# A change to a kernel

A Trainium2 kernel in raw Bass. Each change is traced through the code before it is run; then its result is given, and at the end why.

## The inputs

From the reference program:

~~~python
D_MODEL = 1024
BATCH = 1
SEQ = 256
DEPTH = 1
CHUNK = 64
Q_BLOCK = 128
EPS = 1e-6
FOX_HEADS = 4
FOX_DIM = 128
GDN_HEADS = 4
GDN_DK = 128
GDN_DV = 128
GDN_CONV = 4
SB_HEADS = 4
SB_DIM = 128
MEM_TOKENS = 256
MEM_HEADS = 4
MEM_DIM = 128
D_FF = 2816
FFN_CONV = 3
N_BRANCH = 3
FOX_W = FOX_HEADS * FOX_DIM
GDN_KW = GDN_HEADS * GDN_DK
GDN_VW = GDN_HEADS * GDN_DV
SB_W = SB_HEADS * SB_DIM
MEM_W = MEM_HEADS * MEM_DIM
IN_SPLITS = (
    FOX_W, FOX_W, FOX_W, FOX_HEADS,
    GDN_KW, GDN_KW, GDN_VW, GDN_HEADS, GDN_HEADS, GDN_VW,
    SB_W, SB_W, SB_W,
    N_BRANCH * D_MODEL,
)
N_IN = sum(IN_SPLITS)
RET_WIDTH = D_MODEL // 2
RET_HEADS = 4
RET_HEAD_DIM = RET_WIDTH // RET_HEADS
CONV_WIDTH = D_MODEL - RET_WIDTH
CONV_GROUPS = 8
CONV_K = 3
MIX_WIDTH = RET_WIDTH + CONV_WIDTH
IN_COLS = 4 * RET_WIDTH + 3 * CONV_WIDTH
CHUNK_2 = 128
ROPE_BASE = 10000.0
N_GROUPS = 8
EXPERTS_PER_GROUP = 8
N_EXPERTS = N_GROUPS * EXPERTS_PER_GROUP
TOP_K = 2
MOE_BLOCK = 128
def setup_inputs(seed=0):
    out = dict(first_inputs(seed))
    for name, value in second_inputs(seed + 1).items():
        if name != "x":
            out[name + "_2"] = value
    return out
def setup_inputs(seed=0):
    import zlib
    import numpy as np
    out = dict(_drawn_inputs(seed))
    spreads = {}
    factors = {'fox_qnorm': 5.192,
     'fox_knorm': 7.632,
     'gdn_onorm': 3.56,
     'gate_bias': 8.0,
     'norm_xq': 8.0,
     'norm_mem': 8.0,
     'mq_norm': 8.0,
     'mk_norm': 8.0,
     'ffn_conv_b': 4.565,
     'ret_gn_w_2': 5.577,
     'norm2_w_2': 3.207,
     'router_g_b_2': 8.0,
     'router_e_b_2': 8.0,
     'final_norm_w_2': 2.845}
    for name, (base, spread) in spreads.items():
        noise = np.random.default_rng([zlib.crc32(name.encode()), seed]).standard_normal(out[name].shape)
        drawn = base * np.exp(spread * noise) if base else spread * noise
        out[name] = __import__('jax').numpy.asarray(drawn.astype(out[name].dtype))
    for name, factor in factors.items():
        out[name] = (out[name] * factor).astype(out[name].dtype)
    return out
~~~

## The kernel

This version passes the check below. Parts that the changes do not touch are left out, as marked.

~~~python
from contextlib import ExitStack
import numpy as np
import concourse.bass as bass
from concourse import mybir
ALU = mybir.AluOpType
ACT = mybir.ActivationFunctionType
F32 = mybir.dt.float32
I32 = mybir.dt.int32
BF16 = mybir.dt.bfloat16
F32R = mybir.dt.float32r
AX = mybir.AxisListType.X
P = 128
T = 256
TT = T // P
D = 1024
DC = D // P
# ... lines 17 to 44 left out
C2, NC2 = columns(("rot", P), ("cosq", T), ("sinq", T), ("cosk", T), ("sink", T), ("decay", H * 384))
SM, NSM = columns(("norm_mix", DC), ("norm_xq", DC), ("norm_mem", DC), ("norm_ffn", DC), ("norm1", DC),
# ... lines 47 to 58 left out
def program(nc, c1_in, c2_in, sm_in, rb_in, x_in, mem_in, dense_in, rows_w_in, router_w_in, experts_in, out):
    with ExitStack() as ctx:
        sems = {}
        def sem(name):
            if name not in sems:
                sems[name] = ctx.enter_context(nc.semaphore(name))
            return sems[name]
# ... lines 66 to 71 left out
        def half(v, w=T):
            return v.rearrange("p (a b) -> p a b", b=w)
        def placed(name, at, shape, dtype=F32):
            assert at + int(np.prod(shape)) <= WORDS, (name, at, shape)
            t = nc.alloc_sbuf_tensor_at(name, [P, *shape], dtype, offset=arena_at + 4 * at)
            return t[(slice(None),) * (1 + len(shape))]
        def rounded(name, at, *shape):
            return placed(name, at, shape, F32R)
        def carve(stage, at, *parts):
            tensors = {}
            for name, *shape in parts:
                tensors[name] = placed(f"{stage}_{name}", at, shape)
                at += int(np.prod(shape))
            return tensors, at
        A, FREE = carve("a", 0, ("gdn_qk", H, 2, T), ("gdn_v", H, T), ("kd", 2 * H, 2, P), ("k_in", 2 * H, P),
                        ("k_tail", 2 * H, P), ("eg", H, T))
        RING = FREE
        raw = carve("w", RING, ("raw", RAW, UNIT))[0]["raw"]
        w_low = rounded("w_low", RING, RAW, UNIT)
        w_high = rounded("w_high", RING + RAW * UNIT, HIGH, UNIT)
        RINGS_END = RING + (RAW + HIGH) * UNIT
        assert RINGS_END == 6 * SLOT, RINGS_END
        B, LATE = carve("all", RINGS_END, ("c1", NC1), ("sm", NSM), ("rb", 72), ("x", DC, T), ("h", DC, T), ("h_lo", DC, T),
                        ("sq", DC, T))
        c1, sm, rb, x, h, sq = (B[k] for k in ("c1", "sm", "rb", "x", "h", "sq"))
        H_AT = LATE - 3 * DC * T
        h_high, h_low = rounded("h_high", H_AT, DC, T), rounded("h_low", H_AT + DC * T, DC, T)
        AB, _ = carve("a", LATE, ("t", 2 * H, P), ("u", 2 * H, P), ("fox_q", H, T), ("fox_k", H, T), ("fox_v", TT, 512),
# ... lines 100 to 102 left out
        A["tmp"] = carve("a", _ - DC * ROWS_W, ("tmp", 512))[0]["tmp"]
        A["h"] = carve("a", LATE, ("h", DC, T))[0]["h"]
        A["lm"], A["xx"] = (half(sq[:, 4 * i:4 * i + 4, :].rearrange("p a b -> p (a b)"), P) for i in range(2))
        A["gsb"] = half(sq[:, 4:8, :].rearrange("p a b -> p (a b)"), 512)
        A["tmp2"] = carve("a", LATE, ("tmp2", 4, 512))[0]["tmp2"]
        W4 = H * T
        ya = rounded("ya_high", LATE + 2 * W4, H, T), rounded("ya_low", LATE + 3 * W4, H, T)
        yc = rounded("yc_high", LATE + 5 * W4, H, T), rounded("yc_low", LATE + 6 * W4, H, T)
        yb = rounded("yb_high", LATE + 9 * W4, H, T), rounded("yb_low", LATE + 8 * W4, H, T)
        A["mixed"] = carve("a", 0, ("mixed", DC, T))[0]["mixed"]
        mixed = rounded("mixed_high", 3 * W4, DC, T), rounded("mixed_low", 5 * W4, DC, T)
        M, _ = carve("m", LATE, ("mem", DC, T), ("hm_hi", DC, T), ("hm_lo", DC, T), ("q", H, T), ("k", H, T), ("v", TT, 512),
# ... lines 115 to 126 stand in the diff
                     ("scat", T), ("count", 80))
        X["zero"] = placed("x_zero", X_END, (512,), BF16)
        X_END += 256
        X["router_w"] = carve("x", RINGS_END + -(-C1["levels"].start // 8) * 8, ("router_w", DC, 72))[0]["router_w"]
# ... lines 131 to 134 left out
        def S_(name, i=0, base=0, rows=P):
            c = SM[name].start + i
            return sm[base:base + rows, c:c + 1]
        ident = C("ident")
        class Banks:
# ... lines 140 to 153 left out
            def wait(self, eng, unit):
                n = self.units[unit]
                eng.wait_ge(*self.full(unit))
                return psum[:, self.banks[n % len(self.banks)], :]
            def release(self, eng, unit):
                eng.sem_inc(sem(f"{self.name}_empty{self.units[unit] % len(self.banks)}"), 1)
            def emptied(self, ins, unit):
                ins.then_inc(sem(f"{self.name}_empty{self.units[unit] % len(self.banks)}"), 1)
        proj = Banks("proj", (0, 1, 2, 3))
        aux = Banks("aux", (4, 5, 6, 7))
        GU_BANK = (6, 4)
        E_W, E_END = carve("e", 0, *((f"{nm}{b}", *shape) for b in range(2)
                                 for nm, shape in (("gu", (DC, 2, 512)), ("dn", (4, D)))))
        assert E_END == RINGS_END
        E_W["gu2"] = carve("e", X_END, ("gu2", DC, 2, 512))[0]["gu2"]
        E_W["dn2"] = carve("e", H_AT + DC * T, ("dn2", 4, D))[0]["dn2"]
# ... lines 170 to 181 left out
            return w_high[:, ORDER[name] % HIGH, :]
        def low(name):
            return w_low[:, place(name), :]
        NORMS = ("mix", "mem", "xq", "ffn", "n1", "n2", "final")
# ... lines 186 to 192 stand in the diff
        def _(pe):
            mm = nc.tensor.matmul
            def parts(name, kc):
                pe.wait_ge(sem("w_low"), ORDER[name] + 1)
                return [v.rearrange("p (k n) -> p k n", k=kc) for v in (high(name), low(name))]
            def product(ps, w, src, start, stop, **kw):
                mm(ps, w[0], src[0], start=start, stop=False, **kw)
                mm(ps, w[0], src[1], start=False, stop=False, **kw)
                return mm(ps, w[1], src[0], start=False, stop=stop, **kw)
            def chunk_of(pair, *at):
                return [v[(slice(None), *at)] for v in pair]
# ... lines 204 to 209 stand in the diff
                    pe.wait_ge(sem(ready[0]), seen[0])
            def unit(name, src=HI, ready=None, order=range(DC)):
                w, seen = parts(name, DC), [0]
                ps = half(proj.fill(pe, name))
                for i in range(2):
                    for k in order:
                        chunk_ready(ready, k, seen)
                        last = product(ps[:, i, :], chunk_of(w, k, slice(i * P, (i + 1) * P)), chunk_of(src, k, slice(None)),
                                       k == order[0], k == order[-1])
                proj.filled(last, name)
                done[name] = proj.full(name)
            def unit_tok(name, src=HI):
                w = parts(name, DC)
                ps = half(proj.fill(pe, name))
                for t in range(TT):
                    for k in range(DC):
                        last = product(ps[:, t, :], chunk_of(src, k, slice(t * P, (t + 1) * P)), chunk_of(w, k, slice(None)),
# ... lines 227 to 229 left out
            def unit_o(tile, u, src, ready):
                name = f"{tile}_{u // 2}"
                w, seen = parts(name, H), [0]
                ps = half(proj.fill(pe, f"{tile}{u}"))
                for i in range(2):
                    n = 2 * (u % 2) + i
                    for k in range(H):
                        chunk_ready((ready, lambda k: k + 1) if u == 0 else None, k, seen)
                        last = product(ps[:, i, :], chunk_of(w, k, slice(n * P, (n + 1) * P)), chunk_of(src, k, slice(None)),
# ... lines 239 to 241 left out
            def mean_square(name, first=0, last=DC):
                ps = aux.fill(pe, f"ms_{name}") if first == 0 else psum[:, 4 + aux.units[f"ms_{name}"] % 4, :]
                for k in range(first, last):
                    pe.wait_ge(sem("squares"), quarter(name, k // 2))
                    ins = mm(ps[:, 0:T], C("inv1024"), sq[:, k, :], start=(k == 0), stop=(k == DC - 1))
                if last == DC:
                    aux.filled(ins, f"ms_{name}")
            def head_sums(name, ready, src, width, weights="inv128", heads=range(H)):
                for hd in heads:
                    ps = aux.fill(pe, f"{name}{hd}")
                    pe.wait_ge(sem(ready), hd + 1)
                    aux.filled(mm(ps[:, 0:width], C(weights, n=P), src(hd), start=True, stop=True), f"{name}{hd}")
            pe.wait_ge(sem("consts_loaded"), 32)
            mean_square("mix")
            unit("gq0", HI, split_input("mix")); unit("gq1")
# ... lines 257 to 287 left out
            for t in range(TT):
                for nm, src, ready in (("k", lambda hd: A["gdn_qk"][:, hd, 1, t * P:(t + 1) * P], "gdn_k"),
                                       ("v", lambda hd: A["gdn_v"][:, hd, t * P:(t + 1) * P], "gdn_v")):
                    pe.wait_ge(sem(ready), H)
# ... lines 292 to 324 left out
            def pv(name, hd, ready, pt, v):
                ps = aux.fill(pe, f"{name}{hd}")
                pe.wait_ge(sem(ready), hd + 1)
# ... lines 328 to 444 left out
            def branch(b, src, ready, steps):
# ... lines 446 to 450 left out
                for hf in range(2):
# ... lines 452 to 454 left out
                    for p in range(2):
                        o_unit(b, hf, p, src, ready)
# ... lines 457 to 469 left out
            mean_square("mem")
            unit("out10", mixed); unit("out11", mixed)
            unit("mk0", hm, split_input("mem"))
            mean_square("xq")
            unit("mk1", hm)
            unit("mq0", HI, split_input("xq"))
# ... lines 476 to 504 left out
            for hd in range(H):
                mem_turn(hd)
                if hd + 2 < H:
                    mem_scores(hd + 2)
# ... lines 509 to 528 stand in the diff
                ends = j == FC // 2 - 1
                steps = [(c, n) for c in range(2) for n in range(DC)]
                for c, n in sorted(steps, key=lambda step: step[1] // 2) if ends else steps:
                    if n == 0:
                        pe.wait_ge(sem("ffn_act"), 2 * j + c + 1)
                    last = product(down_ps[n // 2][:, n % 2, :], chunk_of(w, c, slice(n * P, (n + 1) * P)),
                                   chunk_of((act_high, act_low), (2 * j + c) % 4, slice(None)),
                                   j == 0 and c == 0 and n % 2 == 0, ends and c == 1, skip_group_check=True)
                    if ends and c == 1 and n % 2:
                        aux.filled(last, f"down{n // 2}")
# ... lines 539 to 552 stand in the diff
                for q in range(2):
                    ps = half(aux.fill(pe, f"rot_{nm}{q}"))
                    pe.wait_ge(sem(f"raw_{nm}"), q + 1)
# ... lines 556 to 563 stand in the diff
                pe.wait_ge(sem("ret_q"), hd // 2 + 1)
                pe.wait_ge(sem("ret_k"), hd // 2 + 1)
                q, k = R["q"][:, hd, :], R["k"][:, hd, :]
                mm(ps[:, 0:T], k[:, 0:P], q, start=True, stop=True)
                aux.filled(mm(ps[:, T:384], k[:, P:T], q[:, P:T], start=True, stop=True), f"rs{hd}")
# ... lines 569 to 571 left out
            pv("ro", 0, "ret_p", R["pt"], R["v"]); pv("ro", 1, "ret_p", R["pt"], R["v"])
            ret_scores(2); ret_scores(3)
            unit("gc21")
            pv("ro", 2, "ret_p", R["pt"], R["v"]); pv("ro", 3, "ret_p", R["pt"], R["v"])
            unit("u20")
            head_sums("rm", "ret_o", lambda hd: R["qraw"][:, hd, :], T)
# ... lines 578 to 584 left out
            mean_square("n2", 0, 4)
            unit("o211", cat)
            mean_square("n2", 4)
# ... lines 588 to 667 left out
            for k in range(DC):
                pe.wait_ge(sem("squares"), quarter("final", k // 2))
# ... lines 670 to 672 left out
        def _(act):
            chain = [0]
            ac = nc.scalar.activation
            def link(ins):
                chain[0] += 1
                ins.then_inc(sem("act_chain"), 1)
                act.wait_ge(sem("act_chain"), chain[0])
# ... lines 680 to 684 left out
            def root(unit, out, n=T):
# ... lines 686 to 688 left out
                aux.release(act, unit)
                act.sem_inc(sem("root_ready"), 1)
            def squares(name, src, ready, counts=(1, 2, 3, 4)):
                for q in range(DC // 2):
                    act.wait_ge(sem(ready), counts[q])
                    ac(sq[:, 2 * q:2 * q + 2, :], src[:, 2 * q:2 * q + 2, :], ACT.Square).then_inc(sem("squares"), 1)
            def high_parts(name, src, dst):
# ... lines 696 to 701 stand in the diff
                    w = UNITS[w_next[0]]
                    act.wait_ge(*loaded(w))
                    if w_next[0] >= HIGH:
                        act.wait_ge(*done[UNITS[w_next[0] - HIGH]])
                    ac(high(w), raw[:, place(w), :], ACT.Copy).then_inc(sem("w_high"), 1)
# ... lines 707 to 715 left out
            cv = lambda ch, tap: S_("gdn_conv", 4 * ch + tap)
            def conv_dst(ch):
                return A["gdn_qk"][:, ch % H, ch // H, :] if ch < 2 * H else A["gdn_v"][:, ch % H, :]
            for nm, first in (("gq", 0), ("gk", H), ("gv", 2 * H)):
                for u in range(2):
                    ps = half(proj.wait(act, f"{nm}{u}"))
                    for i in range(2):
                        ch = first + 2 * u + i
                        last = ac(conv_dst(ch), ps[:, i, :], ACT.Copy, scale=cv(ch, 3))
# ... lines 725 to 728 left out
            ac(rw[0:H, 4, :], ps[0:H, 0:T], ACT.Abs, bias=S_("rows", 0, 0, H))
            ac(rw[64:64 + H, 4, :], ps[64:64 + H, 0:T], ACT.Abs, bias=S_("rows", 2, 64, H))
            link(ac(rw[32:32 + H, 2, :], ps[32:32 + H, 0:T], ACT.Sigmoid))
            ac(rw[0:H, 4, :], rw[0:H, 4, :], ACT.Exp, scale=-1.0)
            ac(A["st"][64:64 + H, 30:31], S_("rows", 1, 64, H), ACT.Exp)
            link(ac(rw[64:64 + H, 4, :], rw[64:64 + H, 4, :], ACT.Exp, scale=-1.0))
# ... lines 735 to 789 left out
            def sb_evac(u):
# ... lines 791 to 798 left out
                act.sem_inc(sem(f"sb_{nm[1]}"), 1)
# ... lines 800 to 802 left out
            for t in range(TT):
                ps = aux.wait(act, f"turn_k{t}")
                for hd in range(H):
                    un = t * H + hd
                    ac(A["k_in"][:, un, :], ps[:, hd * P:(hd + 1) * P], ACT.Copy, scale=A["tok"][:, t, 16 + hd:17 + hd])
                    last = ac(A["k_tail"][:, un, :], ps[:, hd * P:(hd + 1) * P], ACT.Copy,
                              scale=A["tok"][:, t, 4 + hd:5 + hd])
                aux.emptied(last, f"turn_k{t}")
                ps = aux.wait(act, f"turn_v{t}")
                for hd in range(H):
                    un = t * H + hd
                    last = ac(A["v_in"][:, un, :], ps[:, hd * P:(hd + 1) * P], ACT.Copy,
                              scale=A["tok"][:, t, 8 + hd:9 + hd])
# ... lines 816 to 818 left out
            def solve_evac(lv, t):
                ps = aux.wait(act, f"x{lv}{t}")
                for hd in range(H):
                    un = t * H + hd
                    last = ac(A["xx"][:, un, :], ps[:, hd * P:(hd + 1) * P], ACT.Copy,
                              scale=A["tok"][:, t, 8 + hd:9 + hd])
                link(last)
                aux.release(act, f"x{lv}{t}")
                act.sem_inc(sem("gdn_xx"), 1)
# ... lines 828 to 835 left out
            def turned(name, hd, buf, n, done):
# ... lines 837 to 839 left out
                act.sem_inc(sem(done), 1)
# ... lines 841 to 859 left out
            for t in range(TT):
# ... lines 861 to 864 left out
                act.sem_inc(sem("gdn_w"), 1)
# ... lines 866 to 879 left out
            def gates(b, hf, p):
# ... lines 881 to 892 left out
                act.sem_inc(sem("gate"), 1)
# ... lines 894 to 925 left out
            def mem_keys(u):
                ps = proj.wait(act, f"mk{u}")
                ac(M["sq"][:, 2 * u:2 * u + 2, :], half(ps), ACT.Square)
                link(ac(M["k"][:, 2 * u:2 * u + 2, :], half(ps), ACT.Copy))
                proj.release(act, f"mk{u}")
                act.sem_inc(sem("mem_sq_k"), 2)
# ... lines 932 to 939 left out
            for u in range(2):
                ps = proj.wait(act, f"mq{u}")
                ac(M["sq_q"][:, 2 * u:2 * u + 2, :], half(ps), ACT.Square)
                link(ac(M["q"][:, 2 * u:2 * u + 2, :], half(ps), ACT.Copy))
                proj.release(act, f"mq{u}")
                act.sem_inc(sem("mem_sq_q"), 2)
                ahead(f"mq{u}")
            def mem_values(u):
                ps = half(proj.wait(act, f"mv{u}"))
                proj.emptied(ac(M["v"][:, :, u * 256:(u + 1) * 256], ps, ACT.Copy), f"mv{u}")
# ... lines 950 to 956 left out
            def mem_exp(hd):
# ... lines 958 to 964 left out
                aux.release(act, f"mS{hd}")
                act.sem_inc(sem("mem_exp"), 1)
# ... lines 967 to 970 left out
            for hd in range(H):
                turned("mpt", hd, M["pt"], 512, "mem_pT")
                if hd + 2 < H:
                    mem_exp(hd + 2)
# ... lines 975 to 980 stand in the diff
            high_parts("ffn", M["mem"], h_high)
            ahead("mo_1")
# ... lines 983 to 989 stand in the diff
                    ch = g * FC + c
                    last = ac(F["y"][:, c % 3, g, :], ps[:, g, :], ACT.Identity, bias=S_("ffn_b", ch),
                              scale=S_("ffn_conv", 3 * ch + 2))
                last.then_inc(sem("ffn_tap"), 1)
                ahead(f"U{c}")
            def silu(c):
                act.wait_ge(sem("ffn_conv"), c + 1)
                ac(F["sa"][:, c % 3, :], F["y"][:, c % 3, 0, :], ACT.Silu).then_inc(sem("ffn_silu"), 1)
            for c in range(FC + 1):
                if c < FC:
                    tap(c)
                if c:
# ... lines 1002 to 1007 stand in the diff
            high_parts("n1", R["cat"], h_high)
            ahead(f"D{FC // 2 - 1}")
            for nm in ("q", "k"):
                for u in range(2):
                    ps = proj.wait(act, f"{nm}2{u}")
                    link(ac(R[f"{nm}raw"][:, 2 * u:2 * u + 2, :], half(ps), ACT.Copy))
                    proj.release(act, f"{nm}2{u}")
                    ahead(f"{nm}2{u}")
                    act.sem_inc(sem(f"raw_{nm}"), 1)
            for u in range(2):
                ps = half(proj.wait(act, f"v2{u}"))
                link(ac(R["v"][:, :, u * 256:(u + 1) * 256], ps, ACT.Copy))
                proj.release(act, f"v2{u}")
                act.sem_inc(sem("ret_v"), 1)
                ahead(f"v2{u}")
            def ret_out(hd):
# ... lines 1024 to 1026 left out
                link(ac(R["qraw"][:, hd, :], ps[:, 0:T], ACT.Copy))
                aux.release(act, f"ro{hd}")
                act.sem_inc(sem("ret_o"), 1)
            for u in range(2):
                ps = proj.wait(act, f"gc2{u}")
                link(ac(R["gc"][:, 2 * u:2 * u + 2, :], half(ps), ACT.Copy))
                proj.release(act, f"gc2{u}")
                act.sem_inc(sem("conv_gc"), 1)
# ... lines 1035 to 1041 left out
            for hd in range(H):
                act.wait_ge(sem("ret_d"), hd + 1)
                if hd == 0:
                    act.wait_ge(sem("normed"), chunks("n1"))
                ac(sq[:, hd, :], R["qraw"][:, hd, :], ACT.Square).then_inc(sem("ret_d2"), 1)
            ahead("u21")
            for u in range(2):
                act.wait_ge(sem("conv_in"), u + 1)
                for i in range(2):
                    ch = 2 * u + i
                    last = ac(R["cat"][:, H + ch, :], R["gc"][:, ch, :], ACT.Copy, scale=S_("conv2", 3 * ch + 2))
# ... lines 1053 to 1055 left out
            for u in range(2):
                ps = proj.wait(act, f"gb2{u}")
                link(ac(R["gb"][:, 2 * u:2 * u + 2, :], half(ps), ACT.Copy))
                proj.release(act, f"gb2{u}")
                act.sem_inc(sem("conv_gb"), 1)
                ahead(f"gb2{u}")
            for u in range(2):
# ... lines 1063 to 1065 left out
                act.sem_inc(sem("ret_g"), 1)
# ... lines 1067 to 1072 left out
            for t in range(TT):
                for hf in range(2):
                    ps = proj.wait(act, f"htok{t}{hf}")
                    ac(X["htok"][:, t, hf * 512:(hf + 1) * 512], ps, ACT.Copy).then_inc(sem("htok"), 1)
# ... lines 1077 to 1087 left out
            with act.Fori(0, n_iter) as i:
                act.wait_ge(sem("xt_lo"), i + 1)
                ac(X["xt"][:, 0:4, :], half(psum[:, 4, :], P), ACT.Copy).then_inc(sem("xt_lo_kept"), 1)
                for j in range(GROUP):
# ... lines 1092 to 1095 left out
                    ac(X["scat"], psum[:, 7, 256:512], ACT.Copy).then_inc(sem("scatter_kept"), 1)
                    act.wait_ge(sem("e_turned"), q)
                    ac(X["actT"], psum[:, GU_BANK[j % 2], 256:384], ACT.Copy).then_inc(sem("e_actT"), 1)
# ... lines 1099 to 1103 left out
        def _(dve):
            V = nc.vector
            chain = [0]
            def link(ins):
                chain[0] += 1
                ins.then_inc(sem("dve_chain"), 1)
                dve.wait_ge(sem("dve_chain"), chain[0])
            roots = [0]
            def inverse_root(rs):
                roots[0] += 1
                dve.wait_ge(sem("root_ready"), roots[0])
                link(V.reciprocal(rs, rs))
            def normalise(name, src, dst, gain, parts=None):
                rs = sq[:, 0, :]
                inverse_root(rs)
                def low_part(q):
                    c = slice(2 * q, 2 * q + 2)
                    dve.wait_ge(sem("input_high"), quarter(name, q))
                    V.tensor_tensor(parts[1][:, c, :], dst[:, c, :], parts[0][:, c, :].bitcast(F32),
                                    ALU.subtract).then_inc(sem("input_low"), 1)
                for k in range(DC):
                    last = V.scalar_tensor_tensor(dst[:, k, :], src[:, k, :], S_(gain, k), rs, ALU.mult, ALU.mult)
                    last.then_inc(sem("normed"), 1)
                    if parts and k >= 3 and k % 2:
                        low_part(k // 2 - 1)
                if parts:
                    low_part(DC // 2 - 1)
            def split(high_part, low_part, src):
# ... lines 1132 to 1137 stand in the diff
                    w = UNITS[w_next[0]]
                    dve.wait_ge(sem("w_high"), w_next[0] + 1)
                    V.tensor_tensor(low(w), raw[:, place(w), :], high(w).bitcast(F32),
                                    ALU.subtract).then_inc(sem("w_low"), 1)
                    w_next[0] += 1
# ... lines 1143 to 1147 left out
            V.tensor_scalar(A["st"][:, 24:25], S_("fox_q"), SCALE, None, ALU.mult)
# ... lines 1149 to 1151 left out
            for nm, first in (("gq", 0), ("gk", H), ("gv", 2 * H)):
                for u in range(2):
# ... lines 1154 to 1156 left out
                    for s in (1, 2, 3):
                        for i in range(2):
                            ch = first + 2 * u + i
                            o = conv_dst(ch)[:, s:T]
                            ins = V.scalar_tensor_tensor(o, ps[:, i, 0:T - s], S_("gdn_conv", 4 * ch + 3 - s), o,
# ... lines 1162 to 1167 left out
                    proj.release(dve, f"{nm}{u}")
# ... lines 1169 to 1173 left out
            V.tensor_scalar(rw[0:H, 4, :], ps[0:H, 0:T], S_("rows", 0, 0, H), 0.0, ALU.add, ALU.min)
            link(V.tensor_scalar(rw[64:64 + H, 4, :], ps[64:64 + H, 0:T], S_("rows", 2, 64, H), 0.0, ALU.add, ALU.max))
            V.tensor_tensor(rw[0:H, 4, :], rw[0:H, 4, :], rw[0:H, 5, :], ALU.subtract)
# ... lines 1177 to 1179 left out
            dve.sem_inc(sem("fox_c"), 1)
            link(V.tensor_tensor_scan(rw[64:64 + H, 0, :], C("reset", H, base=64), rw[64:64 + H, 4, :], 0.0, ALU.mult, ALU.add))
            g4 = half(rw[64:64 + H, 0, :], CHUNK)
            V.tensor_tensor(half(rw[64:64 + H, 1, :], CHUNK),
                            g4[:, :, CHUNK - 1:CHUNK].broadcast_to([H, T // CHUNK, CHUNK]), g4,
                            ALU.subtract).then_inc(sem("gdn_tail"), 1)
            lows("fk1")
            for hd in range(H):
                rs = sq[:, 2 * hd:2 * hd + 2, :]
                inverse_root(rs)
                V.scalar_tensor_tensor(A["gdn_qk"][:, hd, 0, :], A["gdn_qk"][:, hd, 0, :], SCALE, rs[:, 0, :],
                                       ALU.mult, ALU.mult)
                V.tensor_tensor(A["gdn_qk"][:, hd, 1, :], A["gdn_qk"][:, hd, 1, :], rs[:, 1, :],
# ... lines 1193 to 1199 left out
            dve.sem_inc(sem("gdn_cols"), 1)
# ... lines 1201 to 1217 left out
            for nm, gain in (("q", A["st"][:, 24:25]), ("k", S_("fox_k"))):
                for hd in range(H):
                    rs = sq[:, (0 if nm == "q" else H) + hd, :]
                    inverse_root(rs)
                    o = A[f"fox_{nm}"][:, hd, :]
                    V.scalar_tensor_tensor(o, o, gain, rs, ALU.mult, ALU.mult).then_inc(sem(f"fox_{nm}n"), 1)
# ... lines 1224 to 1240 left out
            def solve_sub(lv, t, nm):
                ps = half(aux.wait(dve, f"{nm}{lv}{t}"), P)
                o = A[nm][:, t * H:(t + 1) * H, :]
                src = ident.rearrange("p (a b) -> p a b", a=1).broadcast_to([P, H, P]) if lv == 0 else o
                link(V.tensor_tensor(o, src, ps, ALU.subtract))
                aux.release(dve, f"{nm}{lv}{t}")
                dve.sem_inc(sem(f"gdn_{nm}"), 1)
# ... lines 1248 to 1268 left out
            def head_out(unit, hd, dst, done):
# ... lines 1270 to 1272 left out
                dve.sem_inc(sem(done), 1)
# ... lines 1274 to 1303 left out
            def state(n):
# ... lines 1305 to 1314 left out
                dve.sem_inc(sem("gdn_state"), 1)
            def vnew(n):
# ... lines 1317 to 1321 left out
                dve.sem_inc(sem("gdn_vnew"), 1)
# ... lines 1323 to 1328 left out
            def sb_masked(hd):
# ... lines 1330 to 1333 left out
                dve.sem_inc(sem("sb_s"), 1)
            ng = [0]
            def mix(b, hf, p):
# ... lines 1337 to 1353 left out
                dve.sem_inc(sem("gate_used"), 1)
# ... lines 1355 to 1362 left out
            for hd in range(H):
                if hd == 2:
                    lows("oc_1")
                rs = sq[:, hd, :]
                inverse_root(rs)
                o = A["gdn_v"][:, hd, :]
                link(V.scalar_tensor_tensor(o, o, S_("gdn_o"), rs, ALU.mult, ALU.mult))
# ... lines 1370 to 1376 left out
            def residual(names, done, n=0):
                for nm in names:
                    ps = proj.wait(dve, nm)
                    o = x[:, 2 * n:2 * n + 2, :]
                    link(V.tensor_tensor(o, o, half(ps), ALU.add))
                    proj.release(dve, nm)
                    dve.sem_inc(sem(done), 1)
                    n += 1
            residual(("out00", "out01"), "x1")
# ... lines 1386 to 1388 left out
            residual(("out10", "out11"), "x1", 2)
# ... lines 1390 to 1392 left out
            V.tensor_scalar(M["st"][:, 24:25], S_("mq"), SCALE, None, ALU.mult)
            def mem_norm(nm, gain, heads):
                for hd in heads:
                    rs = M["sq" if nm == "k" else "sq_q"][:, hd, :]
                    inverse_root(rs)
                    o = M[nm][:, hd, :]
                    V.scalar_tensor_tensor(o, o, gain, rs, ALU.mult, ALU.mult).then_inc(sem("mem_qk"), 1)
            mem_norm("k", S_("mk"), range(H))
# ... lines 1401 to 1408 left out
            def mem_norm_p(hd):
# ... lines 1410 to 1413 left out
                V.tensor_tensor(o, o, st[:, 6:8].rearrange("p (a b) -> p a b", b=1).broadcast_to([P, TT, T]),
                                ALU.mult).then_inc(sem("mem_p"), 1)
            mout = lambda hd: head_out("mpv", hd, ym, "ym")
            mem_max(0)
            mem_norm("q", M["st"][:, 24:25], (2,))
            mem_max(1); mem_norm_p(0); mem_norm_p(1)
# ... lines 1420 to 1432 stand in the diff
                        ch = g * FC + c
                        o = F["y"][:, c % 3, g, s:T]
# ... lines 1435 to 1441 stand in the diff
                if c >= 4:
                    dve.wait_ge(sem("ffn_act_used"), c - 3)
                link(V.tensor_tensor(F["act"][:, c % 2, :], F["sa"][:, c % 3, :], F["y"][:, c % 3, 1, :], ALU.mult))
                split(act_high[:, c % 4, :], act_low[:, c % 4, :], F["act"][:, c % 2, :]).then_inc(sem("ffn_act"), 1)
            for c in range(FC + 1):
                if c < FC:
                    taps(c)
                if c:
                    product(c - 1)
# ... lines 1451 to 1453 left out
                    lows(f"D{c // 2}")
            for b in range(4):
                ps = aux.wait(dve, f"down{b}")
                o = x[:, 2 * b:2 * b + 2, :]
# ... lines 1458 to 1467 stand in the diff
                for q in range(2):
                    ps = half(aux.wait(dve, f"rot_{nm}{q}"))
                    raw, o = R[f"{nm}raw"][:, 2 * q:2 * q + 2, :], R[nm][:, 2 * q:2 * q + 2, :]
                    V.tensor_tensor(o, ps, sin, ALU.mult)
                    link(V.tensor_tensor(raw, raw, cos, ALU.mult))
                    link(V.tensor_tensor(o, o, raw, ALU.add))
                    aux.release(dve, f"rot_{nm}{q}")
                    dve.sem_inc(sem(f"ret_{nm}"), 1)
# ... lines 1476 to 1479 left out
            def ret_decay(hd):
                ps = aux.wait(dve, f"rs{hd}")
                if hd >= 2:
                    dve.wait_ge(sem("ret_o"), hd - 1)
                d0 = C2["decay"].start + hd * 384
                link(V.tensor_tensor(R["pt"][:, hd % 2, :], ps[:, 0:384], R["c2"][:, d0:d0 + 384], ALU.mult))
                aux.release(dve, f"rs{hd}")
                dve.sem_inc(sem("ret_p"), 1)
# ... lines 1488 to 1492 left out
            def conv_in(u):
                ps = half(proj.wait(dve, f"u2{u}"))
                dve.wait_ge(sem("conv_gc"), u + 1)
                o = R["gc"][:, 2 * u:2 * u + 2, :]
                link(V.tensor_tensor(o, o, ps, ALU.mult))
                proj.release(dve, f"u2{u}")
                dve.sem_inc(sem("conv_in"), 1)
            conv_in(0)
            for hd in range(H):
                ps = aux.wait(dve, f"rm{hd}")
                o = R["qraw"][:, hd, :]
                link(V.tensor_tensor(o, o, ps[:, 0:T], ALU.subtract))
                aux.release(dve, f"rm{hd}")
                dve.sem_inc(sem("ret_d"), 1)
# ... lines 1507 to 1509 left out
            for u in range(2):
                dve.wait_ge(sem("conv_tap"), u + 1)
                for s in (1, 2):
                    for i in range(2):
                        ch = 2 * u + i
                        o = R["cat"][:, H + ch, s:T]
                        last = V.scalar_tensor_tensor(o, R["gc"][:, ch, 0:T - s], S_("conv2", 3 * ch + 2 - s), o,
                                                      ALU.mult, ALU.add)
                    link(last)
            for hd in range(H):
                rs = sq[:, hd, :]
                inverse_root(rs)
# ... lines 1522 to 1531 left out
            for hd in range(H):
# ... lines 1533 to 1536 left out
                split(cat[0][:, hd, :], cat[1][:, hd, :], R["cat"][:, hd, :]).then_inc(sem("cat"), 1)
# ... lines 1538 to 1543 left out
            dve.sem_inc(sem("zeroed"), 1)
# ... lines 1545 to 1551 left out
            dve.sem_inc(sem("group_max"), 1)
# ... lines 1553 to 1576 left out
            V.tensor_tensor(r[:, :, 5:6], r[:, :, 4:5], r[:, :, 3:4], ALU.subtract).then_inc(sem("expert_max"), 1)
# ... lines 1578 to 1592 left out
            dve.sem_inc(sem("ranked"), 1)
# ... lines 1594 to 1658 left out
        def _(sp):
# ... lines 1660 to 1662 left out
            for n, name in enumerate(UNITS):
# ... lines 1664 to 1672 left out
                if name == "U4":
                    sp.wait_ge(sem("x1"), 4)
                    sp.dma_start(R["c2"], c2_in).then_inc(sem("c2_loaded"), 16)
# ... lines 1676 to 1714 left out
def constants():
# ... lines 1716 to 1746 left out
    c2 = np.zeros((P, NC2), np.float32)
# ... lines 1748 to 1767 left out
def kernel(**inputs):
# ... lines 1769 to 1776 left out
    c1, c2 = constants()
# ... lines 1778 to 1821 left out
    up, dn = a["w_up"][0], a["w_down"][0]
# ... lines 1823 to 1852 left out
~~~

## The check

Each version is built for the chip and then run in the instruction-level simulator with its race detector on. The run must end, and the outputs must be finite and agree with the reference within bounds. A version can fail by a data race, a semaphore race, a deadlock, NaN or inf, wrong values, a read of memory that it has not written, or a refusal by the build. The simulator fills memory that was never written with NaN and refuses most reads of bytes that still belong to an earlier tile.

## Change 1, to the kernel above

~~~diff
--- before.py
+++ after.py
@@ -115,12 +115,18 @@
                      ("s", 2, 512), ("pt", 2, 512), ("st", 32), ("sq", H, T), ("sq_q", H, T))
         hm = rounded("hm_high", LATE + 2 * W4, DC, T), rounded("hm_low", LATE + 4 * W4, DC, T)
         ym = rounded("ym_high", LATE + 6 * W4, H, T), rounded("ym_low", LATE + 7 * W4, H, T)
-        F, _ = carve("f", LATE + DC * T, ("y", 3, 2, T), ("sa", 3, T), ("act", 2, T), ("act_hi", 4, T), ("act_lo", 4, T))
-        act_high, act_low = rounded("act_high", _ - 2 * W4, 4, T), rounded("act_low", _ - W4, 4, T)
+        F, _ = carve("f", LATE + DC * T, ("y", 3, 2, T), ("sa", 3, T), ("act", 2, T), ("act_hi", 4, T), ("act_lo", 4, T),
+                     ("ym", 5, T), ("g_hi", DC, T), ("g_lo", DC, T), ("up", 2, 2, T))
+        F_G = LATE + 8 * W4
+        act_high, act_low = rounded("act_high", F_G - 13 * T, 4, T), rounded("act_low", F_G - 9 * T, 4, T)
+        f_gained = rounded("f_gained_high", F_G, DC, T), rounded("f_gained_low", F_G + DC * T, DC, T)
         R, _ = carve("r", LATE, ("cat", DC, T), ("q", H, T), ("k", H, T), ("kraw", H, T), ("v", TT, 512), ("qraw", H, T),
                      ("g", H, T), ("gb", H, T), ("gc", H, T), ("pt", 2, 384))
         R["c2"] = carve("r", 0, ("c2", NC2))[0]["c2"]
         cat = rounded("cat_high", LATE + 2 * W4, DC, T), rounded("cat_low", LATE + 4 * W4, DC, T)
+        R_G = LATE + DC * T + 6 * W4
+        R_END = -(-_ // 8) * 8
+        r_gained = rounded("r_gained_high", R_G, DC, T), rounded("r_gained_low", R_END, DC, T)
         X, X_END = carve("x", LATE, ("lg", TT, 72), ("one_g", TT, 8), ("el", TT, E), ("r", TT, 64),
                      ("gate", TT, E), ("member", TT, E), ("rank", TT, E), ("htok", TT, D), ("s", TT, GROUP * CAP),
                      ("sg", TT, GROUP * P), ("xt", DC, P), ("sil", P), ("act", P), ("actT", P), ("yb", T),
@@ -186,7 +192,10 @@
         def quarter(name, q):
             return 4 * NORMS.index(name) + q + 1
         def chunks(name, k=DC - 1):
-            return DC * NORMS.index(name) + k + 1
+            return DC * [nm for nm in NORMS].index(name) + k + 1
+        GAINED = ("ffn", "n1")
+        def gained(name, k):
+            return DC * GAINED.index(name) + k + 1
         done = {}
         block = ctx.enter_context(nc.Block())
         @block.tensor
@@ -204,6 +213,8 @@
             HI = (h_high, h_low)
             def split_input(name):
                 return "input_low", lambda k: quarter(name, k // 2)
+            def gained_input(name):
+                return "gained_low", lambda k: gained(name, k)
             def chunk_ready(ready, k, seen):
                 if ready and ready[1](k) > seen[0]:
                     seen[0] = ready[1](k)
@@ -509,20 +520,22 @@
                 mem_pv(hd)
             for u in range(4):
                 unit_o("mo", u, ym, "ym")
-                if u == 2:
-                    mean_square("ffn", 0, 4)
-            mean_square("ffn", 4)
             def up(c):
                 name = f"U{c}"
                 w, seen = parts(name, DC), [0]
                 ps = half(proj.fill(pe, f"up{c}"))
+                ready = {0: gained_input("ffn"), 2: split_input("ffn")}.get(c)
                 for g in range(2):
                     for k in range(DC):
-                        chunk_ready(split_input("ffn") if c == 0 else None, k, seen)
-                        last = product(ps[:, g, :], chunk_of(w, k, slice(g * P, (g + 1) * P)), chunk_of(HI, k, slice(None)),
-                                       k == 0, k == DC - 1)
+                        chunk_ready(ready, k, seen)
+                        last = product(ps[:, g, :], chunk_of(w, k, slice(g * P, (g + 1) * P)),
+                                       chunk_of(f_gained if c < 2 else HI, k, slice(None)), k == 0, k == DC - 1)
+                    if c == 0 and g == 0:
+                        mean_square("ffn")
                 proj.filled(last, f"up{c}")
                 done[name] = proj.full(f"up{c}")
+            up(0)
+            up(1)
             down_ps = [half(aux.fill(pe, f"down{b}")) for b in range(4)]
             def down(j):
                 w = parts(f"D{j}", 2)
@@ -539,14 +552,11 @@
                     elif not ends and n == DC - 1:
                         last.then_inc(sem("ffn_act_used"), 1)
                 done[f"D{j}"] = aux.full("down3") if ends else (sem("ffn_act_used"), 2 * j + 2)
-            up(0)
-            up(1)
             for c in range(0, FC, 2):
                 if c + 2 < FC:
                     up(c + 2)
                     up(c + 3)
                 down(c // 2)
-            mean_square("n1")
             pe.wait_ge(sem("c2_loaded"), 16)
             rot = R["c2"][:, C2["rot"]]
             def rotate(nm):
@@ -556,8 +566,11 @@
                     for i in range(2):
                         last = mm(ps[:, i, :], rot, R[f"{nm}raw"][:, 2 * q + i, :], start=True, stop=True)
                     aux.filled(last, f"rot_{nm}{q}")
-            unit("q20", HI, split_input("n1")); unit("q21")
-            unit("k20"); rotate("q"); unit("k21")
+            unit("q20", r_gained, gained_input("n1"))
+            mean_square("n1")
+            unit("q21", r_gained)
+            unit("k20", r_gained); rotate("q"); unit("k21", r_gained)
+            pe.wait_ge(sem("input_low"), quarter("n1", 3))
             unit_tok("v20"); rotate("k"); unit_tok("v21")
             def ret_scores(hd):
                 ps = aux.fill(pe, f"rs{hd}")
@@ -696,6 +709,11 @@
                 for q in range(DC // 2):
                     act.wait_ge(sem("normed"), chunks(name, 2 * q + 1))
                     ac(dst[:, 2 * q:2 * q + 2, :], src[:, 2 * q:2 * q + 2, :], ACT.Copy).then_inc(sem("input_high"), 1)
+            def gained_high(name, src, ready, gain, dst):
+                for k in range(DC):
+                    if k % 2 == 0:
+                        act.wait_ge(sem(ready), k // 2 + 1)
+                    ac(dst[:, k, :], src[:, k, :], ACT.Copy, scale=S_(gain, k)).then_inc(sem("gained_high"), 1)
             w_next = [0]
             def ahead(name, n=HIGH):
                 while w_next[0] <= min(ORDER[name] + n, LAST):
@@ -975,6 +993,7 @@
             ahead("mv1")
             act.wait_ge(sem("normed"), chunks("xq"))
             ahead("mo_0")
+            gained_high("ffn", x, "x2", "norm_ffn", f_gained[0])
             squares("ffn", x, "x2")
             warm(ACT.Sqrt)
             root("ms_ffn", sq[:, 0, :])
@@ -983,7 +1002,11 @@
             def tap(c):
                 if c >= 4 and c % 2 == 0:
                     ahead(f"D{c // 2 - 2}")
-                ps = half(proj.wait(act, f"up{c}"))
+                if c < 2:
+                    act.wait_ge(sem("up_scaled"), c + 1)
+                    ps = F["up"][:, c, :, :]
+                else:
+                    ps = half(proj.wait(act, f"up{c}"))
                 if c >= 3:
                     act.wait_ge(sem("ffn_act"), c - 2)
                 for g in range(2):
@@ -1002,6 +1025,7 @@
                     silu(c - 1)
             ahead(f"D{FC // 2 - 2}")
             act.wait_ge(sem("normed"), chunks("ffn"))
+            gained_high("n1", x, "x3", "norm1", r_gained[0])
             squares("n1", x, "x3")
             warm(ACT.Sqrt)
             root("ms_n1", sq[:, 0, :])
@@ -1132,6 +1156,16 @@
                 link(V.tensor_copy(high_part, src))
                 return V.tensor_tensor(low_part, src, high_part.bitcast(F32), ALU.subtract)
             H_PARTS = (h_high, h_low)
+            def gained_low(name, src, gain, parts, k):
+                dve.wait_ge(sem("gained_high"), gained(name, k))
+                V.scalar_tensor_tensor(parts[1][:, k, :], src[:, k, :], S_(gain, k), parts[0][:, k, :].bitcast(F32),
+                                       ALU.mult, ALU.subtract).then_inc(sem("gained_low"), 1)
+            def ffn_low(*ks):
+                for k in ks:
+                    gained_low("ffn", x, "norm_ffn", f_gained, k)
+            def n1_low(*ks):
+                for k in ks:
+                    gained_low("n1", x, "norm1", r_gained, k)
             w_next = [0]
             def lows(name, n=0):
                 while w_next[0] <= min(ORDER[name] + n, LAST):
@@ -1420,13 +1454,21 @@
             mem_norm("q", M["st"][:, 24:25], (3,))
             mem_max(2); mout(0); mem_norm_p(2); mem_max(3); mout(1); lows("mo_1"); mem_norm_p(3); mout(2); mout(3)
             lows("U0")
-            residual(("mo0", "mo1"), "x2")
+            residual(("mo0",), "x2")
+            residual(("mo1",), "x2", 1); ffn_low(0, 1)
+            residual(("mo2",), "x2", 2); ffn_low(2, 3)
+            residual(("mo3",), "x2", 3); ffn_low(4, 5, 6, 7)
             lows("U1")
-            residual(("mo2", "mo3"), "x2", 2)
             normalise("ffn", x, M["mem"], "norm_ffn", H_PARTS)
             lows("U2")
             def taps(c):
                 ps = half(proj.wait(dve, f"up{c}"))
+                if c < 2:
+                    rs = sq[:, 0:1, :].broadcast_to([P, 2, T])
+                    link(V.tensor_tensor(F["up"][:, c, :, :], ps, rs, ALU.mult))
+                    proj.release(dve, f"up{c}")
+                    dve.sem_inc(sem("up_scaled"), 1)
+                    ps = F["up"][:, c, :, :]
                 dve.wait_ge(sem("ffn_tap"), c + 1)
                 for s in (1, 2):
                     for g in range(2):
@@ -1435,7 +1477,8 @@
                         last = V.scalar_tensor_tensor(o, ps[:, g, 0:T - s], S_("ffn_conv", 3 * ch + 2 - s), o,
                                                       ALU.mult, ALU.add)
                     link(last)
-                proj.release(dve, f"up{c}")
+                if c >= 2:
+                    proj.release(dve, f"up{c}")
                 dve.sem_inc(sem("ffn_conv"), 1)
             def product(c):
                 dve.wait_ge(sem("ffn_silu"), c + 1)
@@ -1458,10 +1501,16 @@
                 link(V.tensor_tensor(o, o, half(ps), ALU.add))
                 aux.release(dve, f"down{b}")
                 dve.sem_inc(sem("x3"), 1)
+                if b:
+                    n1_low(2 * b - 2, 2 * b - 1)
+            n1_low(6, 7)
             lows("q21")
             normalise("n1", x, R["cat"], "norm1", H_PARTS)
+            dve.wait_ge(sem("c2_loaded"), 16)
+            for f in ("cosq", "sinq", "cosk", "sink"):
+                V.tensor_tensor(R["c2"][:, C2[f]], R["c2"][:, C2[f]], sq[:, 0, :], ALU.mult).then_inc(sem("turns"), 1)
             lows("v20")
-            dve.wait_ge(sem("c2_loaded"), 16)
+            dve.wait_ge(sem("turns"), 4)
             def rotary(nm):
                 cos, sin = (R["c2"][:, C2[f"{f}{nm}"]].rearrange("p (a b) -> p a b", a=1).broadcast_to([P, 2, T])
                             for f in ("cos", "sin"))
~~~

### Trace

1. Hunks in order. SBUF carving: F gains ym filler, g_hi, g_lo, up; `f_gained` and `r_gained` are placed. Helper `gained`, with `chunks` rewritten. PE: `gained_input`; up(0) and up(1) read `f_gained`, mean_square("ffn") moves inside up(0), `split_input("ffn")` moves to c==2; up(0)/up(1) move ahead of the down fills; q20, q21, k20, k21 read `r_gained`, mean_square("n1") follows q20, and a PE wait on input_low precedes v20. ACT: `gained_high` for ffn and n1; tap reads F["up"] for c<2. DVE: `gained_low`; residual split per unit; scaling into F["up"]; n1_low; rotary tables multiplied by sq[:,0,:] with semaphore turns.

2. `chunks` is `DC * [nm for nm in NORMS].index(name) + k + 1`: the same number as before. `gained("ffn",7)`=8, `gained("n1",0)`=9, `gained("n1",7)`=16.

3. Offsets from LATE in words, W4=1024, DC*T=2048. F: y 2048..3584, sa ..4352, act ..4864, act_hi ..5888, act_lo ..6912, ym ..8192, g_hi 8192..10240, g_lo ..12288, up ..13312. F_G=8192; act_high = 8192-3328 = 4864 and act_low = 8192-2304 = 5888, matching the carve and the old addresses. M by its printed parts: q 6144, k 7168, v 8192, s 9216, pt 10240, st 11264, sq 11296, sq_q 12320..13344. F therefore ends below M's end.

4. Does `f_gained_high` (8192..10240) overwrite live v and s? ACT writes it after `act.wait_ge(sem(ready), k // 2 + 1)` on x2. x2=1 follows mo0's evacuation, and mo0 needs ym at 4, so mpv3 has been evacuated: all pv reads of v and pt, all turns of s, are over. The low half on DVE (over pt, st, sq) comes after x2=2 on the same queue, with the linked residual between. F["up"] over sq_q is later still. ym at 6144..8192, still being read by mo1 to mo3, lies below F_G. Closed.

5. Gained arithmetic: ACT writes rounded x*gain; DVE writes `src*gain - high`. Together they hold x*gain. DVE waits gained_high at k+1, PE waits gained_low at k+1, so ACT's write reaches PE through DVE. ffn_low runs k=0..7 in order. Trip: mo1 gives x2=2, ACT finishes k=0..3, ffn_low(0,1) waits 1 and 2; mo3 gives x2=4, ffn_low(7) waits 8. One incrementing engine per semaphore. Operands: ACT Copy with a [P,1] scale, DVE with one [P,1] scalar and SBUF tensors, legal forms.

6. Is there a cycle in the ffn start? PE up(0) needs w_low for U0 (`lows("U0")` precedes the residuals) and gained_low 8. ACT gained_high needs only x2. Then ACT squares, PE mean_square after g=0, ACT root, DVE normalise. Nothing in that chain waits on up(0)'s g=1. `lows("U1")` needs w_high of U1; previously it stood before x2=3, while ACT stood in squares waiting for x2, so `ahead("mo_0")` has to supply it already. It closes.

7. PSUM: up0's columns for g=0 are finished before g=1 starts, and mean_square goes to an aux bank, so the bit clearing by g=1's first matmul harms no open group (the Trainium skill's PSUM page: clearing is per bank and quadrant, and data stays). Aux order stays ms_ffn, then down0..3.

8. Up scaling: `link(V.tensor_tensor(F["up"][:, c, :, :], ps, rs, ALU.mult))`, release, then up_scaled. For c=0 ACT waits 1, for c=1 it waits 2. rs is sq[:,0,:], made by inverse_root in normalise, earlier on DVE and linked. ACT overwrites sq only in squares("n1"), after x3. ACT no longer reads that PSUM bank, so early release leaves no reader; for c=2 and c=21 the old release remains. DVE taps(0) waits ffn_tap 1, ACT tap(0) waits up_scaled 1 which precedes it. No cycle. The scale is per token, applied before the convolution across tokens, so the value equals the normalised product.

9. up(1) has no wait of its own but follows up(0) on PE, which waited gained_low 8. up(2) waits input_low for ffn up to quarter 3; later ones follow it. M["mem"] and h writes keep their previous waits.

10. `r_gained_high` at R_G = 2048+6144 = 8192..10240: it lies on R gb (8192) and gc (9216). Does gc get written while q20..k21 still read? ACT writes gc after `proj.wait(act, f"gc2{u}")`; gc21 is printed after v21 on PE, and gc20 sits at the left-out lines after k21. ACT also evacuates v2 first, whose units follow k21. PE matmuls complete in order per the Trainium skill's TensorE page, so k21's reads are over. gb is later. pt ends at 11008; `r_gained_low` starts at R_END, at or above that, and ends near 13056 to 13064, below M's end. It covers old f_gained_low and F["up"], whose readers finished before down.

11. The gu2 buffer also lies over these bytes. Its DMA wait is left out; nothing printed shows an early write there.

12. n1 chain: DVE down0 x3=1; down1 x3=2, n1_low(0,1) wait 9, 10; down3 then n1_low(4,5), and last n1_low(6,7) wait 16. ACT's gained_high waits x3 = 1..4. Then `lows("q21")`, whose w_high came before squares in the old order too, since DVE needed it before normalise. PE q20, mean_square, ACT root, DVE normalise: no cycle. k20's low part comes with `lows("v20")` after normalise, which does not need k20.

13. Removed wait: q20 used to wait input_low for n1; v20 and the gc, u, gb and g units read HI. `pe.wait_ge(sem("input_low"), quarter("n1", 3))` before v20 replaces it.

14. Tables: DVE waits c2_loaded, multiplies cosq, sinq, cosk, sink by sq[:,0,:], and waits turns 4 before rotary reads them. q and k unnormalised rotate linearly, and the factor per token multiplies both terms, so both come out normalised. PE reads only the rot columns. ACT's next printed write to sq waits ret_d, after rotary on DVE. Values agree.

15. The riskiest new access is `r_gained_high` over gb and gc, closed by the gc write waiting on a PE unit behind k21. No fault was found on printed lines; the hidden gu2 load is the residual doubt. The forecast is that it passes.

Verdict before the run: it passes the check (chance of passing: 86 in 100).

### Result

The version passed the check.

## Why change 1 passed

A near version failed with a data race:

~~~text
RaceCondition: Single-core race (core 0)
WRITE(f_gained_high_122) without proper synchronization with prior op READ(ym_high_110) which is PE instruction #2762, but this WRITE is only synchronized with PE instructions through #2750.
Prior Instruction I-3335 :  PE Matmult out=[dt.float32@psum_set:[[4096, 128], [1, 256]]] in=[dt.float32r@ym_high_110_set+768:[[1024, 128], [1, 256]], dt.float32r@w_low_56_set+7680:[[10240, 128], [1, 128]]] start_tensor_calc=False stop_tensor_calc=True tile_size=(128, 128) tile_position=(0, 0) 
[cut]
~~~

From that version to this one:

~~~diff
--- before.py
+++ after.py
@@ -117,7 +117,7 @@
         ym = rounded("ym_high", LATE + 6 * W4, H, T), rounded("ym_low", LATE + 7 * W4, H, T)
         F, _ = carve("f", LATE + DC * T, ("y", 3, 2, T), ("sa", 3, T), ("act", 2, T), ("act_hi", 4, T), ("act_lo", 4, T),
-                     ("g_hi", DC, T), ("g_lo", DC, T), ("up", 2, 2, T))
-        F_G = LATE + DC * T + 19 * T
-        act_high, act_low = rounded("act_high", F_G - 2 * W4, 4, T), rounded("act_low", F_G - W4, 4, T)
+                     ("ym", 5, T), ("g_hi", DC, T), ("g_lo", DC, T), ("up", 2, 2, T))
+        F_G = LATE + 8 * W4
+        act_high, act_low = rounded("act_high", F_G - 13 * T, 4, T), rounded("act_low", F_G - 9 * T, 4, T)
         f_gained = rounded("f_gained_high", F_G, DC, T), rounded("f_gained_low", F_G + DC * T, DC, T)
         R, _ = carve("r", LATE, ("cat", DC, T), ("q", H, T), ("k", H, T), ("kraw", H, T), ("v", TT, 512), ("qraw", H, T),
~~~

The place most likely to break is the first `gained_high` write into `f_gained[0]`. ACT makes it after `act.wait_ge(sem(ready), k // 2 + 1)` on `x2`, and `x2` reaches 1 once mo0 is evacuated. PE can still be reading `ym` for mo2 and mo3. No printed semaphore keeps those reads and the write apart; only the addresses do.

From LATE, `ym_high` is words 6144..7168 and `ym_low` 7168..8192. `F_G = LATE + 8 * W4` gives 8192, so `f_gained_high` (8192..10240) starts where `ym` ends. The 5*T filler `("ym", 5, T)` moves the carve from 6912 to 8192, and `F_G - 13 * T` and `F_G - 9 * T` leave `act_high` and `act_low` at 4864 and 5888.

The near version had `F_G = LATE + DC * T + 19 * T`, which is 6912. Its message names the READ of `ym_high_110` at +768, word 6912, exactly its first overlapped word: head 3, against `w_low`, the last product of a group. The WRITE was ordered only through PE #2750, and the read is #2762, 12 later, which is one group of H*3 matmuls. The message does not name the unit, but its `w_low` offset does: a unit is 2048 words (H chunks of 4 * P), so +7680 is place 3, chunk k = 3 at 512 words a chunk, and n = 0. With `n = 2 * (u % 2) + i` that is the first group of mo0 or mo2, and mo0 is over once `x2` is 1, so it is mo2. #2750 therefore lies no earlier than mo1's last matmul; the wait that covers mo1 is likely the one on `done` inside `ahead("mo_0")`, whose setting is left out.

The deciding rule, from the message and the code: a write needs a wait that covers another engine's last reader of its bytes, or other bytes.

On a chip. No chip run of this version is shown, and a pass in the simulator leaves that open.

The trace in hindsight. The forecast was right. Step 4 decided it: it asked about `ym`, still read by later mo units, and closed it with F_G. The address sums in steps 3, 4 and 10 recount correctly. Here are two false steps, both harmless. Step 4 has mo1 still reading `ym` at the write, but the message's numbers put the write after mo1, so only mo2 and mo3 remain. The other is step 8, "ACT overwrites sq only in squares("n1")"; `root("ms_n1", sq[:, 0, :])` and the later `ret_d` Square also write `sq`, all after the up units are scaled.

Steps 6 and 12 take weight supply from left-out unit order and ring sizes, step 10 places gc20 in left-out lines (though the v2 evacuations on ACT close it anyway), and step 11 leaves the gu2 load open. The pass settles these for the simulator.

To carry over. When a new buffer is written as soon as the first of several units is done, compute its word range against every operand the remaining units still read, since the early semaphore covers only the first unit.
